# A change to a kernel

A Trainium2 kernel in raw Bass. Each change is traced through the code before it is run; then its result is given, and at the end why.

## The inputs

From the reference program:

~~~python
D_MODEL = 1024
BATCH = 1
SEQ = 512
DEPTH = 1
GRID_W = 64
CTX_LEN = 256
SSD_HEADS = 8
SSD_HEAD_DIM = 64
SSD_INNER = SSD_HEADS * SSD_HEAD_DIM
SSD_STATE = 64
SSD_GROUPS = 2
SSD_CONV = 5
SSD_XBC = SSD_INNER + 2 * SSD_GROUPS * SSD_STATE
SSD_COLS = SSD_INNER + SSD_XBC + 2 * SSD_HEADS
HG_HEADS = 4
HG_DK = 128
HG_DV = 128
HG_INNER = HG_HEADS * HG_DV
HG_COLS = 5 * HG_INNER
D_MIX = SSD_INNER + HG_INNER
IN_COLS = SSD_COLS + HG_COLS
CHUNK = 64
N_EXPERTS = 32
TOP_K = 4
D_FF = D_MODEL
SWIGLU_ALPHA = 1.702
SWIGLU_LIMIT = 7.0
MOE_BLOCK = 128
EPS = 1e-6
kernel_name = 'hybrid_ssd_hgrn2_moe_diffusion_block'
_drawn_inputs = setup_inputs
def setup_inputs(seed: int = 0) -> dict:
    key = jax.random.key(seed)
    ks = jax.random.split(key, 26)
    f32 = jnp.float32
    nrm = lambda k, shape, s: jax.random.normal(k, shape, f32) * s
    dt0 = jnp.exp(jax.random.uniform(ks[10], (DEPTH, 2, SSD_HEADS), f32, math.log(1e-3), math.log(1e-1)))
    return {
        'x': nrm(ks[0], (BATCH, SEQ, D_MODEL), 1.0),
        'c': nrm(ks[1], (BATCH, D_MODEL), 1.0),
        'ctx': nrm(ks[2], (BATCH, CTX_LEN, D_MODEL), 1.0),
        'c_ctx': nrm(ks[3], (D_MODEL,), 1.0),
        'ada_w': nrm(ks[4], (DEPTH, D_MODEL, 6 * D_MODEL), 0.5 * D_MODEL ** -0.5),
        'ada_b': nrm(ks[5], (DEPTH, 6 * D_MODEL), 0.02),
        'mix_pre_norm': 1.0 + nrm(ks[6], (DEPTH, D_MODEL), 0.02),
        'mix_post_norm': 1.0 + nrm(ks[7], (DEPTH, D_MODEL), 0.02),
        'w_in': nrm(ks[8], (DEPTH, D_MODEL, IN_COLS), D_MODEL ** -0.5),
        'w_out': nrm(ks[9], (DEPTH, D_MIX, D_MODEL), D_MIX ** -0.5),
        'ssd_conv_w': nrm(ks[11], (DEPTH, SSD_CONV, SSD_XBC), SSD_CONV ** -0.5),
        'ssd_conv_b': nrm(ks[12], (DEPTH, SSD_XBC), 0.02),
        'ssd_dt_bias': dt0 + jnp.log(-jnp.expm1(-dt0)),
        'ssd_a_log': jnp.log(jax.random.uniform(ks[13], (DEPTH, 2, SSD_HEADS), f32, 1.0, 16.0)),
        'ssd_d': 1.0 + nrm(ks[14], (DEPTH, SSD_HEADS), 0.1),
        'ssd_norm': 1.0 + nrm(ks[15], (DEPTH, SSD_INNER), 0.02),
        'hg_lb': 1.0 + nrm(ks[16], (DEPTH + 1, 2, HG_INNER), 0.1),
        'hg_norm': 1.0 + nrm(ks[17], (DEPTH, HG_INNER), 0.02),
        'ffn_pre_norm': 1.0 + nrm(ks[18], (DEPTH, D_MODEL), 0.02),
        'ffn_post_norm': 1.0 + nrm(ks[19], (DEPTH, D_MODEL), 0.02),
        'router_w': nrm(ks[20], (DEPTH, D_MODEL, N_EXPERTS), D_MODEL ** -0.5),
        'router_b': nrm(ks[21], (DEPTH, N_EXPERTS), 0.01),
        'moe_w1': nrm(ks[22], (DEPTH, N_EXPERTS, D_MODEL, 2 * D_FF), D_MODEL ** -0.5),
        'moe_b1': nrm(ks[23], (DEPTH, N_EXPERTS, 2 * D_FF), 0.02),
        'moe_w2': nrm(ks[24], (DEPTH, N_EXPERTS, D_FF, D_MODEL), D_FF ** -0.5),
        'moe_b2': nrm(ks[25], (DEPTH, N_EXPERTS, D_MODEL), 0.02),
    }
def setup_inputs(seed=0):
    import zlib
    import numpy as np
    out = dict(_drawn_inputs(seed))
    spreads = {}
    factors = {'ctx': 5.511,
     'c_ctx': 6.275,
     'mix_pre_norm': 2.938,
     'mix_post_norm': 3.113,
     'ssd_conv_b': 3.393,
     'ssd_norm': 4.904,
     'hg_lb': 8.0,
     'hg_norm': 5.884,
     'ffn_post_norm': 25.707,
     'router_b': 4.283,
     'moe_b1': 8.0,
     'moe_b2': 8.0,
     'ssd_d': 2.751}
    for name, (base, spread) in spreads.items():
        noise = np.random.default_rng([zlib.crc32(name.encode()), seed]).standard_normal(out[name].shape)
        drawn = base * np.exp(spread * noise) if base else spread * noise
        out[name] = __import__('jax').numpy.asarray(drawn.astype(out[name].dtype))
    for name, factor in factors.items():
        out[name] = (out[name] * factor).astype(out[name].dtype)
    return out
~~~

## The kernel

This version passes the check below. Parts that the changes do not touch are left out, as marked.

~~~python
from contextlib import ExitStack
import numpy as np
import concourse.bass as bass
from concourse import mybir
F32 = mybir.dt.float32
BF16 = mybir.dt.bfloat16
F16 = mybir.dt.float16
U32 = mybir.dt.uint32
ALU = mybir.AluOpType
ACT = mybir.ActivationFunctionType
AX = mybir.AxisListType.X
P = 128
D = 1024
KD = D // P
# ... lines 15 to 17 left out
NL, NCX = SEQ // P, CTX // P
NT = NL + NCX
# ... lines 20 to 23 left out
HH, HD = 4, 128
HIN = HH * HD
NE, TOPK, DFF = 32, 4, 1024
# ... lines 27 to 38 left out
CW = CONV - 4
CX0 = SEQ + 4
# ... lines 41 to 61 stand in the diff
CONVS = [4, 5, 0, 1, 2, 3]
BACK_G = [("g", t) for t in range(NL)]
BACK_Z = [("z", t) for t in range(NL)]
TAIL = [("ada", j) for j in range(4, 12)]
HDIRS = [[0], [0, 1], [0, 1], [1]]
HSUM = [0, 1, 3, 5, 6]
OUTS = [(n, t) for t in range(NL) for n in ("out0", "out1")]
UNITS = FIRST + HEAD + list(FILL.values()) + BACK1 + BACK_G + BACK_Z + OUTS
NU = {u: i for i, u in enumerate(UNITS)}
# ... lines 71 to 78 stand in the diff
CC, _o = {}, 0
for _n, _w in (("c", 16), ("mpre", 8), ("fpre", 8), ("cw", 30), ("cb", 6), ("adb", 48)):
# ... lines 81 to 100 left out
    m.append(np.eye(P, dtype=bool))
# ... lines 102 to 134 left out
def program(nc, x, ctx_in, cols, rows, w_ada, w_in, w_out, w_rt, w1, w2, bb, cf_in, cu_in, rc_in, out):
    with ExitStack() as es:
        sems = {}
        def sem(n):
            if n not in sems:
                sems[n] = es.enter_context(nc.semaphore(n))
            return sems[n]
# ... lines 142 to 145 left out
        ident, le, ge, gt, lt, ones, iota = [cf[:, i * P:(i + 1) * P] for i in range(7)]
# ... lines 147 to 157 left out
        so = sb("so", [P, 3, NL * HH])
        dts = sb("dts", [P, 5, NT, 16])
        ea = sb("ea", [P, 2, NL, HH])
# ... lines 161 to 164 left out
        arena = sb("arena", [P, ARENA])
# ... lines 166 to 171 left out
        def at(o, n, pat=None, **kw):
            v = arena[:, o:o + n]
            return v.rearrange(pat, **kw) if pat else v
        HT, W0, LA0, K0, CXR0 = take(KD * 768), take(8192), take(4096), take(4096), take(6 * CW)
        QV0, S0, T0, LB0, HN0 = take(5120), take(4096), take(5632), take(2048), take(4096)
# ... lines 177 to 180 left out
        la = at(LA0, 4096, "p (d c n) -> p d c n", d=2, c=NL)
        kk = at(K0, 4096, "p (d c n) -> p d c n", d=2, c=NL)
        lac = at(CXR0, 2048, "p (d c n) -> p d c n", d=2, c=NCX)
        kc = at(CXR0 + 2048, 2048, "p (d c n) -> p d c n", d=2, c=NCX)
        cv = at(CXR0, 6 * CW, "p (m n) -> p m n", m=6)
        qT = at(QV0, 2048, "p (h t) -> p h t", h=HH)
        vv = at(QV0 + 2048, 3072, "p (c n) -> p c n", c=NT)
        Gs = at(T0, 1024, "p (d h t) -> p d h t", d=2, h=HH)
        eG = at(T0 + 1024, 1024, "p (d h t) -> p d h t", d=2, h=HH)
        kT = at(T0 + 2048, 1024, "p (d h t) -> p d h t", d=2, h=HH)
        EE = at(T0 + 3072, 2048, "p (b w h t) -> p b w h t", b=2, w=2, h=HH)
        scr = at(T0 + 5120, 512, "p (h t) -> p h t", h=HH)
# ... lines 193 to 196 left out
        junk = at(T0 + 4096, 1024)
        lbraw = at(T0 + 2048, 2048)
        adaw = at(LA0, 16384, "p (l k n) -> p l k n", l=4, k=2)
        Wk = {r: at(o, 4096, "p (k n) -> p k n", k=2) for r, o in (("A", W0), ("B", W0 + 4096))}
        tk = at(T0 + 1024, 1024, "p (b n) -> p b n", b=2)
        dtT = at(T0 + 3072, NT * P)
        osb = la[:, 0]
        zz = at(LA0 + 2048, 2048, "p (c n) -> p c n", c=NL)
        gg = at(K0, 2048, "p (c n) -> p c n", c=NL)
        SS = at(K0 + 2048, 2048, "p (d c n) -> p d c n", d=2, c=NL)
        xs = at(S0, 3072, "p (t n) -> p t n", t=NT)
        Bt = at(S0 + 3072, 768, "p (t n) -> p t n", t=NT)
        vw = at(T0 + 1024, 1024, "p (b n) -> p b n", b=2)
        ES = at(T0, 2048, "p (b d h t) -> p b d h t", b=2, d=2, h=HH)
        ys = at(T0 + 2048, 1024, "p (b n) -> p b n", b=2)
        yt = at(T0 + 3072, 512)
        nidb, gtb, ltb = [at(S0 + 3904 + 64 * j, 64).bitcast(BF16) for j in range(3)]
        junk2 = at(T0 + 4608, 1024)
        mixT = at(QV0, 4096, "p (k t) -> p k t", k=KD)
        x1 = [at(o + 1024 * j, 1024) for o in (LA0, K0) for j in range(2)]
        x1n = [at(o, 1024) for o in (CXR0, CXR0 + 1024, 32768, 33792)]
# ... lines 218 to 225 stand in the diff
        HALVES = (3, 9)
        M0 = 40960
# ... lines 228 to 245 left out
        dg = at(CXR0, 2048, "p (c k t) -> p c k t", c=NL, k=TOPK)
# ... lines 247 to 254 left out
        rcv = {n: rc[:, s] for n, s in RC.items()}
# ... lines 256 to 275 left out
        M3 = at(T0 + 3456, NL * NE, "p (c e) -> p c e", c=NL)
        OH = at(T0 + 4000, NL * TOPK * NE, "p (c k e) -> p c k e", c=NL, k=TOPK)
        lg = at(T0 + 3584, NL * NE, "p (c e) -> p c e", c=NL)
        rt = at(T0 + 3712, KD * NE, "p (k e) -> p k e", k=KD)
        top = sb("top", [P, NL, 8])
        topi = sb("topi", [P, NL, 8], U32)
        topf = at(T0 + 3968, NL * 8, "p (c k) -> p c k", c=NL)
# ... lines 283 to 292 left out
        ps = [pall[:, b, :] for b in range(8)]
        xn_d = nc.dram_tensor("xn_d", (SEQ, D), F32, kind="Internal").ap()
        x1_d = nc.dram_tensor("x1_d", (SEQ, D), F32, kind="Internal").ap()
        yp_d = nc.dram_tensor("yp_d", (SEQ * TOPK, D), F32, kind="Internal").ap()
        g_d = nc.dram_tensor("g_d", (1, D), F32, kind="Internal").ap()
        ada_d = nc.dram_tensor("ada_d", (8, 512), F32, kind="Internal").ap()
        bp_d = nc.dram_tensor("bp_d", (3, NE, 3 * D), BF16, kind="Internal").ap()
# ... lines 300 to 307 left out
            def done(ins, s):
                ins.then_inc(sem(s), 1)
                n[s] = n.get(s, 0) + 1
                eng.wait_ge(sem(s), n[s])
# ... lines 312 to 314 left out
        def state(d, c):
            if c == (0, NL - 1)[d]:
                return vv[:, NL + d]
# ... lines 318 to 323 stand in the diff
        def _(sp):
            nc.sync.dma_start(cf[:], cf_in).then_inc(sem("consts_in"), 16)
# ... lines 326 to 329 left out
            def load(i):
                name, j = LOADS[i]
                for p in BEFORE[name, j] if i >= 4 else ():
                    sp.wait_ge(sem("unit_done"), LAST[p] + 1)
                if name == "ada":
                    b, l = j // 4, j % 4
                    src = w_ada[256 * l:256 * l + 256, 2048 * b:2048 * b + 2048]
                    to = adaw[:, l] if b == 0 else Wk[ROOM[name, j]]
                elif name == "out":
                    src = w_out[j]
                    to = W[ROOM[name, j]]
                else:
                    o, n = COL[name]
                    src = w_in[:, KD * o:KD * (o + n)]
                    to = W[ROOM[name, j]][:, :, 0:n]
                src = src.rearrange("(k p) n -> p k n", p=P) if name == "ada" else src.rearrange("p (k n) -> p k n", k=KD)
                nc.sync.dma_start(to, src).then_inc(sem(f"ada_in{i}" if i < 4 else f"w_in{ROOM[name, j]}"), 16)
                if LOADS[i - 2] in (("ada", 7), ("ada", 11)):
                    b = LOADS[i - 2][1] // 4 - 1
                    sp.wait_ge(sem("unit_read"), NU[LOADS[i - 2]] + 1)
                    for g in range(4):
                        nc.sync.dma_start(ada_d[4 * b + g:4 * b + g + 1, :], arow[32 * g:32 * g + 1, :]).then_inc(sem("ada_out"), 16)
            for b in range(NT // 2):
                load_x(b)
# ... lines 354 to 372 stand in the diff
            sp.wait_ge(sem("ada_out"), 16 * len(TAIL))
            nc.sync.dma_start(mf[:], ada_d.rearrange("a b -> (a b)")[D:3 * D].rearrange("(m p) -> p m", p=P),
                              allow_slow_non_contiguous=True).then_inc(sem("post_in"), 16)
            for h in range(2):
                nc.sync.dma_start(gw[:, h, :], ada_d.rearrange("a (q b) -> q (a b)", q=1)[:, 3 * D * h:3 * D * h + D].to_broadcast([P, D]))\
# ... lines 378 to 380 left out
            nc.sync.dma_start(pst, rows[:, o:o + 4096].rearrange("a (b n) -> a b n", b=4).to_broadcast([P, 4, D]))\
              .then_inc(sem("post_in"), 16)
            load(AT["out", 0])
            sp.wait_ge(sem("mix_turned"), NL)
            for j, o in enumerate((LA0, K0)):
# ... lines 386 to 394 left out
            def load_bias_heavy(e):
                nc.sync.dma_start(bpt[BIASH, :], bp_d[:, e, :].rearrange("r a n -> r (a n)")).then_inc(sem("biasH_in"), 16)
            def load_bias_light(e):
                nc.sync.dma_start(bpt[BIASL, :], bp_d[:, e, :].rearrange("r a n -> r (a n)")).then_inc(sem("biasL_in"), 16)
# ... lines 399 to 402 left out
            load(AT["out", 1])
            nc.sync.dma_start(rc, rc_in).then_inc(sem("rc_in"), 16)
            sp.wait_ge(sem("bias_stored"), 48)
            load_bias_heavy(FIRST_E)
            for c in range(NL):
# ... lines 408 to 411 left out
                if c == 2:
                    sp.wait_ge(sem("unit_done"), len(UNITS))
# ... lines 414 to 455 left out
            nc.sync.dma_start(gw2, g_d.to_broadcast([P, D])).then_inc(sem("res_in"), 16)
# ... lines 457 to 467 left out
        def _(pe):
            mm = nc.tensor.matmul
            tp = nc.tensor.transpose
            def unit(u):
                name, j = u
                i = AT[group(u)]
                if i < 4:
                    pe.wait_ge(sem(f"ada_in{i}"), 16)
                else:
                    pe.wait_ge(sem(f"w_in{ROOM[group(u)]}"), 16 * ROUND[group(u)])
# ... lines 478 to 481 left out
                elif FREED[u] >= 0:
                    pe.wait_ge(sem("unit_read"), FREED[u] + 1)
                if name == "ada":
                    l = j % 4
                    b = ps[BANK[u]]
                    w = adaw[:, l] if j < 4 else Wk[ROOM[u]]
# ... lines 488 to 495 left out
                w, b = W[ROOM[group(u)]], ps[BANK[u]]
# ... lines 497 to 503 left out
                if name == "ds":
                    pe.wait_ge(sem("unit_read"), NU["dt", 0] + 1)
                    for t in range(NT):
                        last = mm(b[:, t * 16:(t + 1) * 16], dtT[:, t * P:(t + 1) * P], quad[:, 16:32], start=True, stop=True)
                    last.then_inc(sem("unit_done"), 1)
                    return
                for k in range(KD):
                    if u == ("q", 0):
                        pe.wait_ge(sem("h_mod"), k + 1)
                    if name in ("ff", "fb", "v", "g"):
                        a = CTX + j * P if j < NL else (j - NL) * P
                        lhs = hT[:, k, a:a + P]
                        o, rhs = b, w[:, k, :]
# ... lines 517 to 520 left out
                    elif name in ("xl", "bl", "cl"):
                        a = dict(x=j * P, b=0, c=P)[name[0]]
                        o, lhs, rhs = b, w[:, k, a:a + P], hN[:, k, :]
                    elif name in ("xc", "bc"):
                        a = dict(x=j * P, b=0)[name[0]]
# ... lines 526 to 530 left out
            def ada_turn():
                pe.wait_ge(sem("unit_read"), 4)
                for m in range(4):
                    last = tp(ps[3][:, m * P:(m + 1) * P], arow[:, m * P:(m + 1) * P], ident)
                last.then_inc(sem("arow_turned"), 1)
            pe.wait_ge(sem("consts_in"), 32)
            def turn_x(t):
                pe.wait_ge(sem("x_normed"), t + 1)
                for h in range(2):
# ... lines 540 to 544 left out
                    for m in range(4):
                        last = tp(ps[5 + n % 2][:, m * P:(m + 1) * P], xt[:, t, (4 * h + m) * P:(4 * h + m + 1) * P], ident)
                    last.then_inc(sem("x_turned"), 1)
            for t in range(NT):
                turn_x(t)
            pe.wait_ge(sem("sc_ready"), 1)
# ... lines 551 to 557 stand in the diff
                pe.wait_ge(sem("la_ready"), c + 1)
                if c:
                    pe.wait_ge(sem("hu_read"), HSUM[c])
                for d in range(2):
                    for h in range(HH):
# ... lines 563 to 577 stand in the diff
                        pe.wait_ge(sem("level_read"), lv - 1)
                    for h in range(HH):
                        rhs = EE[:, lv % 2, 0, h, :] if L < 7 else qT[:, h, c * P:(c + 1) * P]
# ... lines 581 to 583 left out
                    if L == 0:
                        pe.wait_ge(sem("g_copied"), 2 * (c + 1))
# ... lines 586 to 591 stand in the diff
                        pe.wait_ge(sem("unit_read"), NU["v", c] + 1)
                        pe.wait_ge(sem("hkw"), HSUM[c + 1])
                        for d in HDIRS[c]:
                            for h in range(HH):
                                sl = slice(h * HD, (h + 1) * HD)
                                last = mm(ps[3 + d][:, sl], tk[:, d, sl], vv[:, c, sl], start=True, stop=True)
                            last.then_inc(sem("hu_done"), 1)
# ... lines 599 to 613 stand in the diff
                    pe.wait_ge(sem("hd_exp"), n)
                    far = 1 - t if t == d else None
# ... lines 616 to 620 left out
                    unit(back.pop(0))
                pe.wait_ge(sem("hkw"), n)
                for h in range(HH):
                    sl = slice(h * HD, (h + 1) * HD)
# ... lines 625 to 630 stand in the diff
            pe.wait_ge(sem("unit_read"), NU["ds", 0] + 1)
            for c in range(NL):
                if c >= 2:
                    pe.wait_ge(sem("o_sum"), c)
                for h in range(HH):
                    sl = slice(h * HD, (h + 1) * HD)
# ... lines 637 to 639 left out
            for u in back:
                unit(u)
# ... lines 642 to 653 left out
            for t in range(NT):
# ... lines 655 to 657 left out
                for m in range(5):
                    b = ps[3 + 2 * (t % 2)][:, m * P:(m + 1) * P] if m < 4 else ps[4 + 2 * (t % 2)][:, 0:P]
                    last = tp(b, cv[:, m, o:o + P], ident)
                last.then_inc(sem("xs_turned"), 1)
            def turn_out(n):
# ... lines 663 to 671 left out
                for m in range(4):
                    last = tp(ps[3][:, m * P:(m + 1) * P], src[:, m * P:(m + 1) * P], ident)
                last.then_inc(sem("mix_turned"), 1)
            back = BACK_G + BACK_Z[:2]
            pe.wait_ge(sem("xs_read"), NT)
            done = 0
            for n, (d, t) in enumerate(STEPS):
# ... lines 679 to 693 left out
                if t > 1 and back:
                    unit(back.pop(0))
# ... lines 696 to 1110 left out
        def _(act):
# ... lines 1112 to 1116 left out
            def read(u):
                name, j = u
                act.wait_ge(sem("unit_done"), NU[u] + 1)
                b = ps[BANK[u]]
                if name == "ada":
                    if j % 4 != 3:
                        if NU[u]:
                            act.wait_ge(sem("unit_read"), NU[u])
                        act.sem_inc(sem("unit_read"), 1)
                        return
                    if j > 3:
                        act.wait_ge(sem("arow_turned"), 1)
                    if j > 7:
                        act.wait_ge(sem("ada_out"), 16 * 4)
                    i = A(arow[:], b, ACT.Copy)
                elif name in ("ff", "fb"):
                    d = int(name == "fb")
                    i = A(kk[:, d, j, :] if j < NL else kc[:, d, j - NL, :], b, ACT.Sigmoid)
                elif name == "q":
                    i = A(qT[:, j, :], b, ACT.Silu)
                elif name == "v":
                    i = A(vv[:, j, :], b, ACT.Copy)
                elif name in ("xl", "bl", "cl", "xc", "bc"):
                    m = dict(x=j, b=4, c=5)[name[0]]
                    if CONVS.index(m) >= 2:
                        act.wait_ge(sem("conv_done"), CONVS.index(m) - 1)
                    else:
                        act.wait_ge(sem("raw_zeroed"), 1)
                    i = A(raw[:, m % 2, 2:2 + SEQ], b, ACT.Copy) if name[1] == "l" else \
                        A(raw[:, m % 2, 6 + SEQ:6 + SEQ + CTX], b[:, 0:CTX], ACT.Copy)
                elif name == "dt":
                    A(dtT[:, CTX:NT * P], b, ACT.Copy)
                    i = A(dtT[:, 0:CTX], ps[6][:, 0:CTX], ACT.Copy)
                elif name == "ds":
                    i = A(dts[:, 0].rearrange("p t n -> p (t n)"), b[:, 0:NT * 16], ACT.Copy)
                elif name == "g":
                    i = A(gg[:, j, :], b, ACT.Silu)
                else:
                    i = A(zz[:, j, :], b, ACT.Silu)
                i.then_inc(sem("unit_read"), 1)
# ... lines 1157 to 1177 left out
            for l in range(4):
                read(("ada", l))
            act.wait_ge(sem("mod_ready"), 2)
            act.wait_ge(sem("h_read"), 2 * NT)
            for k in range(KD):
                last = A(hN[:, k, :], hN[:, k, :], ACT.Identity, bias=mcol[:, k, 0:1], scale=Am[:, k, 0:1])
# ... lines 1184 to 1190 stand in the diff
                A(la[:, :, c, :], la[:, :, c, :], ACT.Ln).then_inc(sem("la_ready"), 1)
            def sums(c):
                if c:
                    act.wait_ge(sem("e_sub"), 7 * c)
                for d in range(2):
                    act.wait_ge(sem("g_done"), 2 * c + d + 1)
                    A(Gs[:, d].rearrange("p h t -> p (h t)"), ps[3 + d], ACT.Copy).then_inc(sem("g_copied"), 1)
            def level(c, L):
# ... lines 1199 to 1217 stand in the diff
                        act.wait_ge(sem("heq"), 2 * (c + 1))
                        for d in HDIRS[c]:
                            act.wait_ge(sem("hd_done"), HSUM[c] + HDIRS[c].index(d) + 1)
                            A(tk[:, d, :], ps[3 + d], ACT.Exp).then_inc(sem("hd_exp"), 1)
                    if L == 3 and c + 1 < NL:
                        log_decay(c + 1)
                    if L == 4:
                        for d in HDIRS[c]:
                            act.wait_ge(sem("hu_done"), HSUM[c] + HDIRS[c].index(d) + 1)
                            A(kk[:, d, c, :], ps[3 + d], ACT.Copy).then_inc(sem("hu_read"), 1)
# ... lines 1228 to 1238 stand in the diff
                    act.wait_ge(sem("hkw"), n - 1)
                act.wait_ge(sem("hd_done"), n + 1)
                A(tk[:, n % 2, :], ps[3], ACT.Exp).then_inc(sem("hd_exp"), 1)
                n += 1
                read(back.pop(0))
# ... lines 1244 to 1251 left out
            for m in range(4):
                while back[0] != ("xl", m):
                    read(back.pop(0))
                read(back.pop(0))
                read(back.pop(0))
                smooth(m)
            read(back.pop(0))
# ... lines 1259 to 1270 left out
            for c in range(NL):
                for h in range(HH):
                    sl = slice(h * HD, (h + 1) * HD)
                    done(A(junk2[:, sl], osb[:, c, sl], ACT.Square, accum_out=so[:, 0, c * HH + h:c * HH + h + 1]), "o_sq")
            act.wait_ge(sem("o_ms"), 1)
            A(so[:, 2], so[:, 1], ACT.Sqrt).then_inc(sem("o_rt"), 1)
            for u in BACK_G + BACK_Z[:2]:
                read(u)
# ... lines 1279 to 1295 left out
            def square_rows(c):
                for h in range(2):
                    u = (f"out{h}", c)
                    act.wait_ge(sem("unit_done"), NU[u] + 1)
                    last = A(junk2[:, 512 * h:512 * h + 512], ps[BANK[u]], ACT.Square, accum_out=so[:, 0, 2 * c + h:2 * c + h + 1])
                done(last, "r_sq")
                act.wait_ge(sem("r_ms"), NT + 2 * c + 1)
                A(ss[:, 2, c:c + 1], ss[:, 1, c:c + 1], ACT.Sqrt, scale=1.0 / D).then_inc(sem("r_rt"), 1)
# ... lines 1304 to 1439 left out
            for c in range(NL):
                act.wait_ge(sem("f_sum"), c + 1)
                A(junk3[:, 512:D], fo[:, c, 512:D], ACT.Square, accum_out=ss[:, 0, 4 + c:5 + c])
# ... lines 1443 to 1445 left out
                A(ss[:, 2, c:c + 1], ss[:, 1, c:c + 1], ACT.Sqrt, scale=1.0 / D).then_inc(sem("r_rt"), 1)
        @block.vector
        def _(v):
            tt, ts, stt, cp = nc.vector.tensor_tensor, nc.vector.tensor_scalar, nc.vector.scalar_tensor_tensor, nc.vector.tensor_copy
            done = chained(v)
            def mean(s, col, width, count):
                v.wait_ge(sem(f"{s}_sq"), count)
                done(ts(ss[:, 1, col], ss[:, 0, col], 1.0 / width, EPS, ALU.mult, ALU.add), f"{s}_ms")
# ... lines 1454 to 1457 left out
            def norm_x(t):
                mean("r", slice(t, t + 1), D, t + 1)
                done(ts(xt[:, t, :], xt[:, t, :], ss[:, 1, t:t + 1], None, ALU.mult), "x_normed")
            def store_x(t):
                for h in range(2):
# ... lines 1463 to 1465 left out
                    done(cp(to, ps[5 + (2 * t + h) % 2].rearrange("p (k t) -> p k t", k=4)), "h_read")
# ... lines 1467 to 1478 left out
            for k in range(KD):
                for s, o in ((1, hT[:, k, 0:CTX]), (0, hT[:, k, CTX:CTX + SEQ])):
                    last = ts(o, o, Am[:, k, s:s + 1], mcol[:, k, s:s + 1], ALU.mult, ALU.add)
                last.then_inc(sem("h_mod"), 1)
            v.wait_ge(sem("rows_in"), 16)
            done(tt(lbraw[:, 0:1024], lbraw[:, 0:1024], lbraw[:, 1024:2048], ALU.subtract), "mod_ready")
# ... lines 1485 to 1499 stand in the diff
                kd, ld = (kk[:, d, j], la[:, d, j]) if j < NL else (kc[:, d, j - NL], lac[:, d, j - NL])
# ... lines 1501 to 1512 stand in the diff
            def conv(m):
                cw, cb = colv[:, CC["cw"]], colv[:, CC["cb"]]
                r = raw[:, m % 2]
                done(ts(cv[:, m, :], r[:, 0:CW], cw[:, 5 * m:5 * m + 1], cb[:, m:m + 1], ALU.mult, ALU.add), "v_chain")
# ... lines 1517 to 1519 left out
            for c in range(NL):
# ... lines 1521 to 1524 left out
                def subtract(L, lv):
                    s = LEVELS[L]
# ... lines 1527 to 1532 left out
                    sh = list(gfl.shape)
                    mf, mb = gfl[:, :, s - 1:s].to_broadcast(sh), gbr[:, :, 0:1].to_broadcast(sh)
                    tt(qr, gfr, mf, ALU.subtract)
                    tt(ql, gbl, mb, ALU.subtract)
                    tt(kl, mf, gfl, ALU.subtract)
                    tt(kr, mb, gbr, ALU.subtract).then_inc(sem("e_sub"), 1)
                def multiply(L, lv):
                    s = LEVELS[L]
                    v.wait_ge(sem("e_exp"), 7 * c + L + 1)
                    kl, kr = halves(EE[:, lv % 2, 1], s)
                    fl, _ = halves(kT[:, 0], s)
                    _, br = halves(kT[:, 1], s)
                    tt(EE[:, lv % 2, 0], EE[:, lv % 2, 0], qT[:, :, cs], ALU.mult)
                    tt(kl, kl, fl, ALU.mult)
                    tt(kr, kr, br, ALU.mult).then_inc(sem("level_ready"), 1)
                def keep(L, lv):
                    v.wait_ge(sem("level_done"), lv + 1)
                    src = ps[5 + lv % 2].rearrange("p (h t) -> p h t", h=HH)
                    if L == 0:
                        ins = cp(scr, src)
                    else:
                        ins = nc.vector.copy_predicated(scr, cu[:, L - 1, :].unsqueeze(1).to_broadcast([P, HH, P]), src)
                    done(ins, "level_read")
                v.wait_ge(sem("g_copied"), 2 * (c + 1))
                subtract(0, lv)
                if c:
# ... lines 1559 to 1565 stand in the diff
                    if L < 7:
                        multiply(L, lv)
                    else:
                        v.wait_ge(sem("level_done"), lv - 1)
                        tt(EE[:, lv % 2, 1], kT[:, 0], kT[:, 1], ALU.add).then_inc(sem("level_ready"), 1)
                    if L == 1 and c:
                        v.wait_ge(sem("ho_done"), c)
                    if L:
                        keep(L - 1, lv - 1)
                    if L == 1:
                        v.wait_ge(sem("hd_done"), HSUM[c + 1])
                        for d in range(2):
                            v.wait_ge(sem("g_read"), 2 * c + d + 1)
                            cp(ea[:, d, c, :], eG[:, d, :, (P - 1, 0)[d]])
                            tt(la[:, d, c, :].rearrange("p (h t) -> p h t", h=HH), eG[:, d], qT[:, :, cs], ALU.mult).then_inc(sem("heq"), 1)
                    if L == 3:
                        for d in HDIRS[c]:
# ... lines 1583 to 1589 stand in the diff
            keep(7, lv - 1)
            done(v.memset(raw, 0.0), "raw_zeroed")
            ts(nidb, ident, -2.0 ** 100, None, ALU.mult)
            cp(gtb, gt)
            done(cp(ltb, lt), "v_chain")
# ... lines 1595 to 1601 left out
            v.wait_ge(sem("unit_read"), NU["ds", 0] + 1)
            done(tt(r0, r0, row["dtb"].unsqueeze(1).to_broadcast([P, NT, 16]), ALU.add), "v_chain")
            done(stt(t3, r0, -1.0, r0, ALU.mult, ALU.max), "dt_ready")
            done(ts(dt_, r0, 0.0, None, ALU.max), "v_chain")
            v.wait_ge(sem("hctx_done"), 2)
            for d in range(2):
                last = cp(vv[:, NL + d], ps[4 + d])
            done(last, "v_chain")
            v.wait_ge(sem("hu_read"), HSUM[NL])
            for j in range(NL - 1):
                for d, c in ((0, j), (1, NL - 1 - j)):
                    for h in range(HH):
                        sl = slice(h * HD, (h + 1) * HD)
                        last = stt(kk[:, d, c, sl], state(d, c)[:, sl], ea[:, d, c, h:h + 1], kk[:, d, c, sl], ALU.mult, ALU.add)
# ... lines 1616 to 1619 left out
            for j, m in enumerate(CONVS):
                v.wait_ge(sem("unit_read"), NU[{4: ("bc", 0), 5: ("cl", 0)}.get(m, ("xc", m))] + 1)
                conv(m)
                if j == 1:
# ... lines 1624 to 1626 left out
                    done(ts(r0, dt_, 1e-37, None, ALU.max), "dt_ready")
            for t in range(NT):
                v.wait_ge(sem("xs_turned"), t + 1)
                cp(xs[:, t, :], ps[3 + 2 * (t % 2)])
                done(cp(Bt[:, t, :], ps[4 + 2 * (t % 2)][:, 0:P]), "xs_read")
# ... lines 1632 to 1634 left out
            done(tt(tot[:, 1], r0[:, NCX:], tot[:, 1], ALU.subtract), "dt_ready")
# ... lines 1636 to 1638 left out
            def weigh(n):
# ... lines 1640 to 1642 left out
                done(tt(split(vw[:, n % 2]), split(xs[:, t]), heads(wt[:, t, 8 * d:8 * d + 8]), ALU.mult), "svw")
            def norm_o():
                v.wait_ge(sem("o_sq"), NL * HH)
                done(ts(so[:, 1], so[:, 0], 1.0 / HD, EPS, ALU.mult, ALU.add), "o_ms")
                v.wait_ge(sem("o_rt"), 1)
                done(nc.vector.reciprocal(so[:, 1], so[:, 2]), "v_chain")
            def finish_o(c):
                for h in range(HH):
                    sl = slice(h * HD, (h + 1) * HD)
                    last = stt(osb[:, c, sl], osb[:, c, sl], so[:, 1, c * HH + h:c * HH + h + 1], row["hnorm"][:, sl], ALU.mult, ALU.mult)
                done(last, "v_chain")
                v.wait_ge(sem("unit_read"), NU["g", c] + 1)
                done(tt(osb[:, c], osb[:, c], gg[:, c], ALU.mult), "mix_ready")
            def store_out(n):
                k, c = MIXES[n]
                v.wait_ge(sem("mix_turned"), n + 1)
                if k == "y":
                    last = cp(mixT[:, 0:4, c * P:(c + 1) * P], ps[3].rearrange("p (m t) -> p m t", m=4))
# ... lines 1661 to 1711 left out
            def finish_y(c):
# ... lines 1713 to 1715 left out
                v.wait_ge(sem("unit_read"), NU["z", c] + 1)
# ... lines 1717 to 1841 left out
            done(nc.vector.tensor_reduce(order, cmp, AX, ALU.add), "v_chain")
            done(ts(cm3, rcv["edges"][0:NE], order, None, ALU.is_gt), "v_chain")
            done(nc.vector.tensor_reduce(hvn, cm3, AX, ALU.add), "v_chain")
# ... lines 1845 to 1874 left out
            def swiglu(b, w, n, by=1):
# ... lines 1876 to 1878 left out
                ts(g3, u[:, :, :, 0], LIMIT, None, ALU.min).then_inc(sem("glu_ready"), by)
                ts(l3, u[:, :, :, 1], LIMIT, -LIMIT, ALU.min, ALU.max).then_inc(sem("u_read"), by)
# ... lines 1881 to 1889 left out
            done(nc.vector.tensor_reduce(gsum[:].rearrange("p c a -> p (c a)"), gate[:], AX, ALU.add), "v_chain")
            done(nc.vector.reciprocal(gsum[:], gsum[:]), "v_chain")
            done(tt(gate[:], gate[:], gsum[:].to_broadcast([P, NL, TOPK]), ALU.mult), "v_chain")
            def keep_slots(n, to, ix):
                v.wait_ge(sem("heavy_moved"), n(1, 1))
                v.wait_ge(sem("idx_ready"), n(2, 1))
                cp(to, ix).then_inc(sem("sp_ready"), 1)
                v.wait_ge(sem("sp_ready"), n(2, 1))
            def do_light(n, small, next_small, more=True):
                v.wait_ge(sem("light_moved"), n(1, 1))
                v.wait_ge(sem("idx_ready"), n(2, 2))
                cp(spL[:], ixL[:, 1:2]).then_inc(sem("sp_ready"), 1)
# ... lines 1902 to 1989 left out
        def _(pool):
# ... lines 1991 to 2020 left out
            def move_second(n, small, next_small):
# ... lines 2022 to 2029 left out
                scatter(g, spL[:, 0:1], yv[:, 0:D // g]).then_inc(sem("light_out"), 16)
# ... lines 2031 to 2086 left out
~~~

## The check

Each version is built for the chip and then run in the instruction-level simulator with its race detector on. The run must end, and the outputs must be finite and agree with the reference within bounds. A version can fail by a data race, a semaphore race, a deadlock, NaN or inf, wrong values, a read of memory that it has not written, or a refusal by the build. The simulator fills memory that was never written with NaN and refuses most reads of bytes that still belong to an earlier tile. The race detector takes semaphore waits and drains, with what follows from them, as order. Queue order serves between TensorE's matmuls and transposes, except in the row-tile case below; on another engine it does not order a compute instruction's write after an earlier compute instruction's read, whatever the distance. It also counts as data races, when nothing orders them, two engines on one PSUM bank and 32-partition quadrant, reads included; two matmuls from different row tiles of one tiling mode into one bank and quadrant; and two Pool instructions in which different Q7 cores both read or both write the same 16 partitions, the cores being counted from each operand's start partition. A wait on an engine's compute instruction covers its earlier compute instructions. Most reads of SBUF or PSUM bytes last written under another tensor's name are refused, padding included.

## Change 1, to the kernel above

~~~diff
--- before.py
+++ after.py
@@ -41,21 +41,22 @@
 COL = dict(z=(0, SIN), xs=(SIN, SIN), bcd=(2 * SIN, XBC - SIN + 2 * SH),
            q=(SSD_COLS, HIN), ff=(SSD_COLS + HIN, HIN), fb=(SSD_COLS + 2 * HIN, HIN),
            v=(SSD_COLS + 3 * HIN, HIN), g=(SSD_COLS + 4 * HIN, HIN))
-LOADS = [("ada", j) for j in range(4)] + [("q", 0), ("ff", 0), ("fb", 0), ("v", 0), ("ada", 4), ("bcd", 0), ("xs", 0)] + \
+LOADS = [("ada", j) for j in range(4)] + [("ff", 0), ("fb", 0), ("q", 0), ("v", 0), ("ada", 4), ("bcd", 0), ("xs", 0)] + \
         [("ada", j) for j in range(5, 12)] + [("g", 0), ("z", 0), ("out", 0), ("out", 1)]
 AT = {n: i for i, n in enumerate(LOADS)}
-ROOM = dict(zip(LOADS[4:], "ABCAACB" + "A" * 7 + "ABAB"))
+ROOM = dict(zip(LOADS[4:], "BCAAACB" + "A" * 7 + "ABAB"))
 ROUND = {u: 1 + sum(ROOM[p] == ROOM[u] for p in LOADS[4:AT[u]]) for u in LOADS[4:]}
 BEFORE = {u: [p for p in LOADS[4:AT[u]] if ROOM[p] == ROOM[u]][-1:] for u in LOADS[4:]}
 FIRST = [("ada", j) for j in range(4)]
-HEAD = [("q", h) for h in range(HH)] + [("ff", 0), ("fb", 0)]
+HEAD = [("ff", 0), ("fb", 0), ("q", 0), ("q", 1), ("q", 2), ("q", 3), ("ff", 1)]
+END = 7
 FILL = {(c, L): u for c, us in enumerate((
-    (("ff", 1), ("fb", 1), ("v", 0), None, ("v", 1)),
-    (("ff", 2), ("fb", 2), ("v", 2), None, ("v", 3)),
-    (("ff", 3), ("fb", 3), ("v", 4), None, ("v", 5)),
-    (("fb", 4), ("fb", 5), ("ff", 4), ("ff", 5), ("ada", 4), None, ("ada", 5)))) for L, u in enumerate(us) if u}
-FREAD = {0: 1, 1: 1, 2: 3, 3: 3, 4: 5, 6: 7}
-FDONE = {0: 2, 1: 2, 2: 4, 3: 4}
+    {0: ("fb", 1), 2: ("v", 0), 4: ("v", 1), END: ("ff", 2)},
+    {0: ("fb", 2), 2: ("v", 2), 4: ("v", 3), END: ("ff", 3)},
+    {0: ("fb", 3), 2: ("v", 4), 4: ("v", 5), END: ("fb", 4)},
+    {0: ("fb", 5), 2: ("ff", 4), 3: ("ada", 4), 4: ("ff", 5), END: ("ada", 5)})) for L, u in us.items()}
+FREAD = {0: 1, 2: 3, 3: 4, 4: 5}
+FDONE = {0: 2, 2: 4, 4: 6}
 BACK1 = [("dt", 0), ("bl", 0), ("ds", 0), ("ada", 6), ("bc", 0), ("cl", 0), ("ada", 7)]
 for _m in range(4):
     BACK1 += [("xl", _m), ("xc", _m), ("ada", 8 + _m)]
@@ -71,8 +72,7 @@
 def group(u):
     n = {"xl": "xs", "xc": "xs", "bl": "bcd", "bc": "bcd", "cl": "bcd", "dt": "bcd", "ds": "bcd"}.get(u[0], u[0])
     return u if n == "ada" else ("out", int(n[3])) if n.startswith("out") else (n, 0)
-TWO = range(NU["fb", 4], len(UNITS))
-BANK = {u: 2 * (j > 3) if n == "ada" else i % 2 if i in TWO else i % 3 for u, i in NU.items() for n, j in (u,)}
+BANK = {u: 2 * (j > 3) if n == "ada" else i % 2 for u, i in NU.items() for n, j in (u,)}
 FREED = {u: max((i for w, i in NU.items() if BANK[w] == BANK[u] and i < NU[u] - (u[1] % 4 if u[0] == "ada" else 0)), default=-1)
          for u in UNITS}
 LAST = {group(u): NU[u] for u in UNITS}
@@ -218,8 +218,8 @@
         Pmf = at(34816, NL * P, "p (c t) -> p c t", c=NL)
         pst = at(HT, 4096, "p (a n) -> p a n", a=4)
         hxT = at(QV0 + 4096, 1024, "p (k t) -> p k t", k=KD)
-        bsrc = at(LA0, 3072)
-        bparts = at(T0, 4608).bitcast(BF16).rearrange("p (r n) -> p r n", r=3)
+        bsrc = at(CXR0, D)[0:3 * NE]
+        bparts = at(CXR0 + D, 1536).bitcast(BF16)[0:3 * NE].rearrange("p (r n) -> p r n", r=3)
         ROOMS = [4096 * r for r in range(4)] + [16384, 20480, 32768, 36864, 24576, 28672]
         room = [at(o, 4096, "p (k n) -> p k n", k=4) for o in ROOMS]
         wr = [r[:, 2 * j:2 * j + 2, :] for r in room for j in range(2)]
@@ -318,6 +318,7 @@
             return kk[:, d, c - 1 + 2 * d]
         def pair(i, base=0):
             return lambda a, b: a * i + (a * base + b)
+        KEYS = (2, 7)
         SMALLS = [i < N_SMALL for i in range(N_HEAVY)] + [False]
         block = es.enter_context(nc.Block())
         @block.sync
@@ -354,19 +355,20 @@
             for i in range(4):
                 load(i)
             o = RR["snorm"]
-            load(AT["q", 0])
             load(AT["ff", 0])
             sp.wait_ge(sem("x_turned"), 2 * NT)
             nc.sync.dma_start(lbraw, rows[:, 0:2048].to_broadcast([P, 2048])).then_inc(sem("rows_in"), 16)
             load(AT["fb", 0])
+            load(AT["q", 0])
             nc.sync.dma_start(cu[:], cu_in.rearrange("p (m t) -> p m t", m=7)).then_inc(sem("post_in"), 16)
             nc.sync.dma_start(rowv[:], rows[:, o:o + NSM].to_broadcast([P, NSM])).then_inc(sem("post_in"), 16)
             sp.wait_ge(sem("unit_done"), 4)
-            nc.sync.dma_start(bsrc[0:NE, :], bb).then_inc(sem("bias_src"), 16)
+            nc.sync.dma_start(bsrc, bb.rearrange("e (j n) -> (e j) n", j=3)).then_inc(sem("bias_src"), 16)
+            load(AT["v", 0])
             sp.wait_ge(sem("bias_split"), 5)
             for r in range(3):
-                nc.sync.dma_start(bp_d[r], bparts[0:NE, r, :]).then_inc(sem("bias_stored"), 16)
-            for i in range(AT["v", 0], AT["z", 0] + 1):
+                nc.sync.dma_start(bp_d[r].rearrange("e (j n) -> (e j) n", j=3), bparts[:, r, :]).then_inc(sem("bias_stored"), 16)
+            for i in range(AT["ada", 4], AT["z", 0] + 1):
                 load(i)
             sp.wait_ge(sem("unit_done"), NU[BACK_G[-1]] + 1)
             sp.wait_ge(sem("conv_done"), len(CONVS))
@@ -551,7 +553,7 @@
             for l in range(4):
                 unit(("ada", l))
             ada_turn()
-            for u in HEAD:
+            for u in HEAD[:4]:
                 unit(u)
             lv = 0
             def sums(c):
@@ -563,15 +565,20 @@
                         sl = slice(h * HD, (h + 1) * HD)
                         last = mm(ps[3 + d][:, sl], la[:, d, c, sl], (le, ge)[d], start=True, stop=True)
                     last.then_inc(sem("g_done"), 1)
-            sums(0)
-            for c in range(NL):
+            def turn_keys(c):
                 if c:
-                    pe.wait_ge(sem("level_read"), 8 * c)
+                    pe.wait_ge(sem("kt_read"), 2 * c)
+                if c >= 2:
+                    pe.wait_ge(sem("ho_read"), c - 1)
                 for d in range(2):
                     for h in range(HH):
-                        last = tp(ps[5 + d][:, h * P:(h + 1) * P], kk[:, d, c, h * HD:(h + 1) * HD], ident)
+                        last = tp(ps[KEYS[d]][:, h * P:(h + 1) * P], kk[:, d, c, h * HD:(h + 1) * HD], ident)
                     last.then_inc(sem("kt_done"), 1)
-                pe.wait_ge(sem("kt_read"), 2 * (c + 1))
+            sums(0)
+            turn_keys(0)
+            for u in HEAD[4:]:
+                unit(u)
+            for c in range(NL):
                 for L in range(8):
                     pe.wait_ge(sem("level_ready"), lv + 1)
                     if lv >= 2:
@@ -586,6 +593,8 @@
                         pe.wait_ge(sem("g_read"), 2 * (c + 1))
                         for d in HDIRS[c]:
                             mm(ps[3 + d], (gt, lt)[d], la[:, d, c, :], start=True, stop=True).then_inc(sem("hd_done"), 1)
+                    if L == 6 and c + 1 < NL:
+                        turn_keys(c + 1)
                     if (c, L) in FILL:
                         unit(FILL[c, L])
                     if L == 3:
@@ -599,15 +608,18 @@
                     if L == 5 and c + 1 < NL:
                         sums(c + 1)
                 pe.wait_ge(sem("level_read"), lv)
+                if c + 1 < NL:
+                    pe.wait_ge(sem("kt_read"), 2 * (c + 2))
                 if c:
                     pe.wait_ge(sem("ho_read"), c)
                 for h in range(HH):
                     sl = slice(h * HD, (h + 1) * HD)
                     last = mm(ps[7][:, sl], scr[:, h, :], vv[:, c, sl], start=True, stop=True)
                 last.then_inc(sem("ho_done"), 1)
+            back = list(BACK1)
+            unit(back.pop(0))
             pe.wait_ge(sem("la_ready"), NL + 1)
             pe.wait_ge(sem("hu_read"), HSUM[NL])
-            back = list(BACK1)
             n = HSUM[NL]
             for d in range(2):
                 for t in range(NCX):
@@ -625,6 +637,7 @@
                     for t in range(NCX):
                         last = mm(ps[4 + d][:, sl], kc[:, d, t, sl], vv[:, NL + t, sl], start=t == 0, stop=t == NCX - 1)
                 last.then_inc(sem("hctx_done"), 1)
+            unit(back.pop(0))
             unit(back.pop(0))
             pe.wait_ge(sem("o_sum"), 1)
             pe.wait_ge(sem("ho_read"), NL)
@@ -1184,7 +1197,7 @@
             last.then_inc(sem("hn_mod"), 1)
             act.wait_ge(sem("mod_ready"), 3)
             A(lbr.rearrange("p d n -> p (d n)"), lbraw[:, 0:1024], ACT.Sigmoid).then_inc(sem("sc_ready"), 1)
-            for u in HEAD:
+            for u in HEAD[:3]:
                 read(u)
             def log_decay(c):
                 act.wait_ge(sem("f_ready"), 2 * (c + 1))
@@ -1199,19 +1212,24 @@
                 act.wait_ge(sem("e_sub"), 7 * c + L + 1)
                 e = EE[:, (8 * c + L) % 2].rearrange("p w h t -> p (w h t)")
                 A(e, e, ACT.Exp).then_inc(sem("e_exp"), 1)
-            log_decay(0)
-            act.wait_ge(sem("bias_stored"), 48)
-            sums(0)
-            level(0, 0)
-            for c in range(NL):
+            def grow(c):
                 if c:
                     act.wait_ge(sem("hu_done"), HSUM[c])
                 for d in range(2):
                     A(eG[:, d].rearrange("p h t -> p (h t)"), ps[3 + d], ACT.Exp).then_inc(sem("g_read"), 1)
+            log_decay(0)
+            read(HEAD[3])
+            sums(0)
+            grow(0)
+            for u in HEAD[4:6]:
+                read(u)
+            level(0, 0)
+            read(HEAD[6])
+            for c in range(NL):
                 for L in range(8):
                     if L + 1 < 7:
                         level(c, L + 1)
-                    for f in range(7):
+                    for f in FREAD:
                         if (c, f) in FILL and FREAD[f] == L:
                             read(FILL[c, f])
                     if L == 2:
@@ -1228,11 +1246,14 @@
                 if c + 1 < NL:
                     sums(c + 1)
                     level(c + 1, 0)
+                    grow(c + 1)
+                read(FILL[c, END])
                 act.wait_ge(sem("ho_done"), c + 1)
                 A(vv[:, c, :], ps[7], ACT.Copy).then_inc(sem("ho_read"), 1)
             act.wait_ge(sem("f_ready"), 2 * NT)
             A(lac, lac, ACT.Ln).then_inc(sem("la_ready"), 1)
             back = list(BACK1)
+            read(back.pop(0))
             n = HSUM[NL]
             for m in range(2 * NCX):
                 if m >= 2:
@@ -1485,15 +1506,13 @@
             v.wait_ge(sem("sc_ready"), 2)
             done(ts(oml, lbr, -1.0, 1.0, ALU.mult, ALU.add), "v_chain")
             def split_bias(n):
-                b, r = bsrc[0:NE, :], n // 2
+                b, r = bsrc, n // 2
                 if n == 0:
                     v.wait_ge(sem("bias_src"), 16)
                 if n % 2 == 0:
-                    done(cp(bparts[0:NE, r, :], b), "bias_split")
+                    done(cp(bparts[:, r, :], b), "bias_split")
                 else:
-                    done(tt(b, b, bparts[0:NE, r, :], ALU.subtract), "bias_split")
-            for n in range(5):
-                split_bias(n)
+                    done(tt(b, b, bparts[:, r, :], ALU.subtract), "bias_split")
             def forget(u):
                 d, j = int(u[0] == "fb"), u[1]
                 v.wait_ge(sem("unit_read"), NU[u] + 1)
@@ -1501,12 +1520,13 @@
                 done(tt(ld, kd, oml[:, d], ALU.mult), "v_chain")
                 done(tt(ld, ld, lbr[:, d], ALU.add), "v_chain")
                 done(ts(kd, ld, -1.0, 1.0, ALU.mult, ALU.add), "f_ready")
-            for u in HEAD:
-                if u[0] == "q":
-                    v.wait_ge(sem("unit_read"), NU[u] + 1)
-                    done(ts(qT[:, u[1]], qT[:, u[1]], HD ** -0.5, None, ALU.mult), "v_chain")
-                else:
-                    forget(u)
+            forget(HEAD[0])
+            forget(HEAD[1])
+            for n in range(5):
+                split_bias(n)
+            for u in HEAD[2:6]:
+                v.wait_ge(sem("unit_read"), NU[u] + 1)
+                done(ts(qT[:, u[1]], qT[:, u[1]], HD ** -0.5, None, ALU.mult), "v_chain")
             v.wait_ge(sem("post_in"), 32)
             done(nc.vector.tensor_reduce(quad[:], ident.rearrange("p (g j) -> p j g", g=4), AX, ALU.add), "v_chain")
             lv = 0
@@ -1559,7 +1579,7 @@
                     keep(7, lv - 1)
                 for d in range(2):
                     v.wait_ge(sem("kt_done"), 2 * c + d + 1)
-                    done(cp(kT[:, d].rearrange("p h t -> p (h t)"), ps[5 + d]), "kt_read")
+                    done(cp(kT[:, d].rearrange("p h t -> p (h t)"), ps[KEYS[d]]), "kt_read")
                 for L in range(8):
                     if L + 1 < 7:
                         subtract(L + 1, lv + 1)
@@ -1583,7 +1603,9 @@
                             n = HSUM[c] + HDIRS[c].index(d)
                             v.wait_ge(sem("hd_exp"), n + 1)
                             tt(tk[:, d], tk[:, d], kk[:, d, c], ALU.mult).then_inc(sem("hkw"), 1)
-                    for f in range(4):
+                    if L == 1 and (HEAD[6] if c == 0 else FILL[c - 1, END])[0] != "ada":
+                        forget(HEAD[6] if c == 0 else FILL[c - 1, END])
+                    for f in FDONE:
                         if (c, f) in FILL and FDONE[f] == L and FILL[c, f][0] != "v":
                             forget(FILL[c, f])
                     lv += 1
~~~

### Trace

1. Hunks in order.
- Tables: `LOADS`, `ROOM`, `HEAD`, `FILL`, `FREAD`, `FDONE`. `ff`/`fb` move ahead of `q`, the fill units move, and `END = 7` is new.
- `BANK`: non-ada units alternate PSUM banks 0 and 1.
- `bsrc`/`bparts`: moved from LA0/T0 to CXR0 and reshaped to 96 rows.
- `KEYS = (2, 7)`: key transposes go to banks 2 and 7 instead of 5 and 6.
- SP: load order, the bias DMA as `(e j) n`, and `load(AT["v", 0])` before the `bias_split` wait.
- PE: `HEAD[:4]`, then `sums(0)`, `turn_keys(0)`, `HEAD[4:]`. `turn_keys(c + 1)` runs at L = 6, with `kt_read` waited at the chunk end. Two BACK1 pops move.
- ACT: `grow` is split out, the `bias_stored` wait is removed, and reads are reordered.
- DVE: `forget` of two units, the bias split, then `q` scaling. `END` is forgotten at L = 1.

2. Unit numbers. FIRST is 0..3, ff0 4, fb0 5, q0 6, q1 7, q2 8, q3 9, ff1 10, fb1 11, v0 12, v1 13, ff2 14, fb2 15, v2 16, v3 17, ff3 18, fb3 19, v4 20, v5 21, fb4 22, fb5 23, ff4 24, ada4 25, ff5 26, ada5 27, dt 28. PE issues at L = 0, 2, (3,) 4, 7, in that order. ACT reads with `FREAD` at L = 1, 3, (4,) 5 and then `END`, in the same order. `unit_read` therefore still counts `NU + 1`.

3. Does `FREED` block anything? q0 (bank 0) waits for ff0's read and q1 for fb0's. ACT does `read` on HEAD[:3] before `log_decay(0)`, and q1 after it. PE finishes q1 before `sums(0)`. ff5 has index 26, the same bank as ff4 at 24, and waits `unit_read` 25, which ACT reaches at L = 3. ada5 has cut-off 27 − 1 = 26, so ada4 (25) now counts and `unit_read` 26 is waited. ACT's `act.sem_inc(sem("unit_read"), 1)` for ada4 at L = 4 supplies it. No cycle.

4. Weights. Room B holds ff0, C fb0, A q0, then v0 and ada4 in A. `BEFORE` for v0 is q0, whose `LAST` is q3 (9), so SP waits `unit_done` 10, which PE reaches without the bias work. `load(AT["v", 0])` does not stall for ever.

5. The first projection on PE is now ff0. What orders it after the modulation of hT? The DVE writes hT in place: `last = ts(o, o, Am[:, k, s:s + 1], mcol[:, k, s:s + 1], ...)`, then `last.then_inc(sem("h_mod"), 1)`, for k = 0..7. PE's only printed wait is

`if u == ("q", 0): pe.wait_ge(sem("h_mod"), k + 1)`.

That line stands outside every hunk, so it is unchanged. Formerly HEAD began with `("q", 0)`, and the in-order PE carried the wait on to everything later. Now `HEAD[0]` is `("ff", 0)`, which falls into `lhs = hT[:, k, a:a + P]` with a = 256 + 0 and no `h_mod` wait.

6. Do earlier PE waits imply `h_mod`? Before ff0 come `x_normed`, `sc_ready` 1, the four ada loads and units, and in `ada_turn` `unit_read` 4. FREED[ff0] = 3 asks `unit_read` 4 as well, and the weight wait is `w_inB` 16. `ada_turn` itself raises `arow_turned`, and ACT's and DVE's modulation columns `mcol`/`Am` come out of that transposed row, so modulation can start only after `ada_turn`. ff0 is the next PE work. Its eight matmuls, and fb0's after it, read hT for tokens 256..383 while DVE may still be to write those bytes. Lines 478 to 481 and 497 to 503 are not printed; nothing in the printed code gives them an `h_mod` wait for ff0. This is an unordered SBUF read against a write, on any schedule, and ff0's value could use unmodulated rows.

7. Bias buffers. `bsrc` is CXR0..+1024 and `bparts` CXR0+1024..+2560, in rows 0..95. Which later tensors lie there? `lac` occupies CXR0..+2048 and `kc` CXR0+2048..+4096. `lac[:, 1, 0]` is at CXR0+1024..1536 and `kc[:, 0, 0]` at CXR0+2048..2560. DVE writes `lac[:, 1, 0]` in `forget(("fb", 4))` at c = 3, L = 1, and ACT writes `kc[:, 0, 0]` reading ff4 at c = 3, L = 3. The readers are the three `nc.sync.dma_start(bp_d[r]..., bparts[:, r, :])`.

8. What makes those DMA reads finish first? ACT's `act.wait_ge(sem("bias_stored"), 48)` was removed. The remaining printed wait is on SP, before `load_bias_heavy`, far later. SP's following loads follow in issue order only. The Trainium skill's page on DMA says the ordering an author has is the completion semaphore, not the queue. So on the printed lines DVE's and ACT's overwrites are unordered with these DMA reads: a second race. The time between them is long, but distance gives no order.

9. Bias shapes: 96 rows by 1024; `e (j n) -> (e j) n` with j = 3 agrees on both sides, and 3 × 1024 bf16 = 1536 words. In `split_bias`, `done` waits on each step. That closes.

10. Key banks. `turn_keys(c)` writes ps[2] and ps[7]. ps[7] is read by ACT for `ho_read`. For c = 2 PE waits `ho_read` 1 and for c = 3 `ho_read` 2, and the output matmul of chunk c waits `kt_read` 2(c + 2), so at c = 2 it waits 8. Bank 2 is thus free before ada4 at c = 3, L = 3. Its source `kk[:, d, c + 1]` was covered by `la_ready` c + 2 in `sums(c + 1)` at L = 5.

11. Does the `kt_read` wait form a cycle? DVE reaches chunk c + 1's key copy after `keep(7)`, which needs `level_done` from PE's L = 7, and `g_copied` 2(c + 2), which ACT's `sums(c + 1)` gives before ACT waits `ho_done` c + 1. `level(c + 1, 0)` needs `e_sub` from `subtract(0, lv)`, which stands before the copy. DVE waits `ho_done` only at L = 1 of the next chunk. No cycle.

12. `grow(c + 1)` writes eG over tk. Its wait `hu_done` HSUM[c + 1] covers PE's last read of tk. `log_decay(c + 2)` at chunk c + 1, L = 3 needs `f_ready` from `END` (forgotten at L = 1) and the f = 0 unit (at L = 2); both precede it on DVE without needing that step of ACT.

13. Weighing. Banks, counters and deadlock candidates hold. ff0 reading hT without `h_mod` is met first and follows on every schedule from the printed order; the `bparts` overwrite comes later. Wrong values would also follow, but the race detector should speak first. Forecast: a data race on hT between PE and DVE.

Verdict before the run: it fails with a data race (chance of passing: 4 in 100).

### Result

The version failed with a data race.

~~~text
RaceCondition: Single-core race (core 0)
READ(arena) without proper synchronization with prior op WRITE(arena) which is DVE instruction #36, but this READ is only synchronized with DVE instructions through #32.
Prior Instruction I-4857 : DVE TensorScalarPtr out=[dt.float32@arena_set+256:[[48152, 128], [1, 512]]] in=[dt.float32@arena_set+256:[[48152, 128], [1, 512]], dt.float32@Am_set:[[16, 128], [1, 1]], dt.float32@mcol_set:[[32, 128], [1, 1]]] op0=AluOpType.mult reverse0=False op1=AluOpType.add reverse1=False apply_transpose=False is_tensor_scalar_addr=False is_scalar_tensor_tensor=False is_tensor_tensor_scan=False negate_second_output=False  update:S[h_mod]++1
Current Instruction I-522 :  PE Matmult wait:S[unit_read]>=4 out=[dt.float32@pall_set:[[4096, 128], [1, 512]]] in=[dt.float32@arena_set+10240:[[48152, 128], [1, 512]], dt.float32@arena_set+256:[[48152, 128], [1, 128]]] start_tensor_calc=True stop_tensor_calc=False tile_size=(128, 128) tile_position=(0, 0) 
~~~

## Trying a fix

Steps 5 and 6 found it: PE's I-522, waiting only for `unit_read` 4, is ordered through DVE #32, while I-4857, #36, raises `h_mod`. The wait must follow `HEAD[0]`. Steps 7 and 8's unordered overwrite of `bparts` needs `bias_stored` 48 before context units are read.

~~~diff
--- before.py
+++ after.py
@@ -511,5 +511,5 @@
                     return
                 for k in range(KD):
-                    if u == ("q", 0):
+                    if u == HEAD[0]:
                         pe.wait_ge(sem("h_mod"), k + 1)
                     if name in ("ff", "fb", "v", "g"):
@@ -1145,4 +1145,6 @@
                 elif name in ("ff", "fb"):
                     d = int(name == "fb")
+                    if j >= NL:
+                        act.wait_ge(sem("bias_stored"), 48)
                     i = A(kk[:, d, j, :] if j < NL else kc[:, d, j - NL, :], b, ACT.Sigmoid)
                 elif name == "q":
~~~

`ff0` now waits for each slice of `hT`, and in-order PE carries that on. ACT meets the store wait first at `("fb", 4)`; its `unit_read` then orders DVE's `lac` writes, and ACT's own `kc` write follows. SP's three stores need only the early `bias_split`, so no cycle appears. The remaining risk is a hidden fault in the moved `BACK1` units or left-out lines. Chance of passing: 80 in 100.

The patched version passed the check.

The run confirms the two hunks together; the patched version was not run on a chip. No run tested the `bias_stored` hunk alone, so the overwrite of `bparts` is argued, not proven. The patch cures the `hT` fault and gives up ff0's unsafe head start; its second hunk brings back on ACT, at a later place, the `bias_stored` wait that the change removed. The forecast's "need only the early `bias_split`" is false: SP issues the stores after `load(AT["v", 0])`, which waits `unit_done` 10; that also closes no cycle.

## Why change 1 failed

The deciding rule comes from the message and the code: a read needs a wait or an explicit drain that covers the write. In the passing kernel q0 headed `HEAD`, so PE took the eight `h_mod` waits there and its in-order queue carried them to ff0 and fb0. A chip could go wrong too: the Trainium skill's architecture page calls engines independent and unsynchronised access to one memory a real hazard, and ff0 could read unmodulated rows.

The trace in hindsight. The forecast of a data race on `hT` was right and by the right cause; steps 5 and 6 decided it.

Step 1 is false in "Two BACK1 pops move": the diff adds two `unit(back.pop(0))` lines on PE and removes none. Step 6's origin of `mcol` and `Am` rests partly on left-out lines.

The second fault of steps 7 and 8 is likely real, but no run showed it: the check stopped at the first race. The overlap is also wider than step 7's two examples, since `lac[:, 1, 1]`, at CXR0+1536, lies in `bparts` too. The patched version has ACT wait before it reads fb4, so DVE's later writes follow through `unit_read`.

To carry over. When a change reorders a list whose first element carries a wait for all later readers on an in-order engine, check that a wait which covers the write still comes before the first reader in the new order; a wait tied to the old first element's name may now come too late.
